# A change to a kernel

A Trainium2 kernel in raw Bass. Each change is traced through the code before it is run; then its result is given, and at the end why.

## The inputs

From the reference program:

~~~python
D_MODEL = 1024
BATCH = 1
SEQ = 2048
DEPTH = 2
DEC_BATCH = 8
DEC_SEQ = 1
PAST_LEN = 2048
PAGE_SIZE = 128
D_MIX = D_MODEL
A_HEADS = 8
A_KV_HEADS = 2
A_HEAD_DIM = 64
A_GROUP = A_HEADS // A_KV_HEADS
A_WIDTH = A_HEADS * A_HEAD_DIM
KV_WIDTH = A_KV_HEADS * A_HEAD_DIM
WINDOW = 128
BLOCK = 128
ROPE_THETA = 10000.0
B_WIDTH = D_MIX // 4
B_HEAD_DIM = 64
B_HEADS = B_WIDTH // B_HEAD_DIM
DECAY_LORA = 32
AAA_LORA = 32
B_SHIFT = 3 * B_WIDTH + DECAY_LORA + AAA_LORA
LNX_EPS = 1e-5 * 8 ** 2
C_WIDTH = D_MIX - A_WIDTH - B_WIDTH
C_BLOCKS = 4
C_BLOCK_DIM = C_WIDTH // C_BLOCKS
CONV_W = 4
LRU_C = 8.0
EPS = 1e-6
IN_SIZES = (A_WIDTH, KV_WIDTH, KV_WIDTH, A_WIDTH, B_SHIFT, B_WIDTH, C_WIDTH, C_WIDTH)
P_IN = sum(IN_SIZES)
IN_OFFSETS = tuple(int(o) for o in np.cumsum(IN_SIZES)[:-1])
B_OFFSETS = (B_WIDTH, 2 * B_WIDTH, 3 * B_WIDTH, 3 * B_WIDTH + DECAY_LORA)
kernel_name = "hymba_swa_rwkv7_rglru_step"
~~~

The reference program's inputs, by name, type and shape:

~~~text
x_prompt: float32 [1, 2048, 1024]
x_sample: float32 [8, 1, 1024]
c_prompt: float32 [1, 1024]
c_sample: float32 [8, 1024]
cache_swa_k: float32 [2, 8, 128, 2, 64]
cache_swa_v: float32 [2, 8, 128, 2, 64]
state_rwkv_shift: float32 [2, 8, 832]
state_rwkv_wkv: float32 [2, 8, 4, 64, 64]
state_lru_conv: float32 [2, 8, 3, 256]
state_lru_h: float32 [2, 8, 256]
norm_pre: float32 [2, 1024]
norm_post: float32 [2, 1024]
w_mod: float32 [2, 1024, 3072]
b_mod: float32 [2, 3072]
w_in: float32 [2, 1024, 2880]
w_out: float32 [2, 1024, 1024]
attn_sinks: float32 [2, 8]
rwkv_mu: float32 [2, 832]
rwkv_w0: float32 [2, 256]
rwkv_w_up: float32 [2, 32, 256]
rwkv_a0: float32 [2, 256]
rwkv_a_up: float32 [2, 32, 256]
rwkv_k_k: float32 [2, 256]
rwkv_k_a: float32 [2, 256]
rwkv_r_k: float32 [2, 4, 64]
rwkv_lnx_w: float32 [2, 256]
rwkv_lnx_b: float32 [2, 256]
lru_conv_w: float32 [2, 4, 256]
lru_conv_b: float32 [2, 256]
lru_gate_a_w: float32 [2, 4, 64, 64]
lru_gate_a_b: float32 [2, 256]
lru_gate_x_w: float32 [2, 4, 64, 64]
lru_gate_x_b: float32 [2, 256]
lru_lambda: float32 [2, 256]
~~~

## The kernel

This version passes the check below. Parts that the changes do not touch are left out, as marked.

~~~python
from contextlib import ExitStack
import numpy as np
import concourse.bass as bass
from concourse import mybir
ALU = mybir.AluOpType
ACT = mybir.ActivationFunctionType
F32 = mybir.dt.float32
BF16 = mybir.dt.bfloat16
AX_X = mybir.AxisListType.X
P = 128
D = 1024
KC = D // P
SEQ = 2048
NT = SEQ // P
DEPTH = 2
B = 8
HD = 64
HALF = HD // 2
HEADS = 8
KV = 2
CH = 64
NCH = P // CH
PAIRS = 2
# ... lines 24 to 33 left out
NEG = -1e30
# ... lines 35 to 50 left out
for _name, _n in (("perm", 128), ("stack", 64), ("rowb", 8), ("cos", 1), ("sin", 1)):
    DCST[_name] = (sum(n for _, n in DCST.values()), _n)
NDCST = sum(n for _, n in DCST.values())
def DONE(n):
    return n + 2
def BEFORE(n):
    return n + 1
# ... lines 58 to 70 left out
def over(ap, axis, count):
    v = ap.unsqueeze(axis)
    shape = list(v.shape)
    shape[axis] = count
    return v.to_broadcast(shape)
TILE_SEMS = """x_squared x_root xn_ready xT_lo xT_hi hT_lo hT_hi
 rk_mm wka_mm wka_out waT_mm v_mm rk_out pB_ready q_mm q_out xs_ready carried tw_ready lora_mm vbT_mm vst_ready
 sq_ready kksum_mm sgw_ready a_ready cum_ready exps_ready bonus_in bd_ready bonus_mm bonus_out
 gA_mm gB_mm ntn_ready q_init g_ready btT_mm bt_out
 xv_mm xv_out conv_ready lru_mm gates_ready lru_exps lru_t lru_root yC_ready kknorm
 gbc_mm gbc_out ga_mm ga_copied ga_out
 rope_ready qT_mm qT_ready
 s0_mm s1_mm neg0 neg1 exp0 exp1 den0 den1 pn0 pn1 pT0_mm pT1_mm pT0_act pT0_dve pT1_act pT1_dve pv0_mm pv_mm yA_ready window_moved
 y_mm y_sums y_root yn_ready ynT_mm yB_ready ytm_ready
 s_mm o0_mm o1_mm o_squared o_root o_ready""".split()
TILE_STEPS = {"inv_mm": 5, "inv_act": 5, "inv_dve": 5, "q_mm5": 5, "q_dve": 5, "rh_ready": 2, "rh_mm": 2, "u_mm": 2,
              "u_act": 2, "s_ready": 2, "sp_ready": 2}
ACT_SEMS = """kknorm lru_root hT_lo x_squared rk_out wka_out pB_ready q_out xv_out tw_ready sgw_ready a_ready
 exps_ready gbc_out inv_act bt_out gates_ready lru_exps qT_ready ga_copied ga_out exp0 exp1
 u_act pT0_act pT1_act o_squared hT_hi""".split()
# ... lines 91 to 100 stand in the diff
    return l * len(steps) + steps.index(step) + 1
DCHUNKS = [(128 * j, 128) for j in range(6)] + [(C_WA, 64), (C_KA, 128)] + [(C_Q + 128 * j, 128) for j in range(4)] + \
    [(C_XC, 128), (C_XC + 128, 128), (C_VA, 128), (C_GB, 128), (C_GB + 128, 128), (C_GC, 128), (C_GC + 128, 128)] + \
    [(C_GA + 128 * j, 128) for j in range(4)]
DGROUPS = ((C_R, 512, (0, 1, 2, 3)), (C_V, 448, (4, 5, 6, 7)), (C_Q, 512, (8, 9, 10, 11)), (C_VA, 384, (14, 12, 13)),
           (C_GB, 512, (15, 16, 17, 18)), (C_GA, 512, (19, 20, 21, 22)))
MODG = 3 * D // 512
MROW, MFOLD = (1, 2, 4, 6, 8, 10), (3, 5, 7, 9, 11, 12)
CG = 32
# ... lines 110 to 118 left out
def program(nc, d):
    with ExitStack() as ctx:
# ... lines 121 to 147 left out
        pB = sb("pB", [P, 7, P + 1])
        xs = sb("xs", [P, 7, P])
        yT = sb("yT", [P, KC, P])
        kT = sb("kT", [P, 2 * P])
        Vt = sb("Vt", [P, 2, P])
        RA = sb("RA", [P, 2056])
# ... lines 154 to 159 left out
        KB = sb("kb", [P, 2, 512])
# ... lines 161 to 166 left out
        S = sb("S", [P, 2, PAIRS, HD])
# ... lines 168 to 172 left out
        xcb = sb("xcb", [P, 2, P + 3])
        hcar = sb("hcar", [P, 2])
# ... lines 175 to 182 left out
        half = [slice(0, HD), slice(HD, P)]
# ... lines 184 to 186 left out
        stB = stBC[:, 0].rearrange("p c t -> p (c t)")
# ... lines 188 to 198 left out
        smp = {k: sem("d_" + k) for k in SAMPLE_SEMS}
        L = {k: sem("l_" + k) for k in (
            "const", "prm", "win", "win_rk", "win_wka", "win_v", "win_gb", "wout", "wmod0", "wmod1", "wmod2", "wmod3", "wmod4", "wmod5", "mod_mm", "modT_mm", "row_mm", "row_out", "act_head", "mod_act", "x2_in", "mod_out", "gpc", "gp_mm", "g0_mm", "g0_out",
            "gp_out", "sp1", "sp2", "sp3", "settled", "padded", "state", "x_in", "rope_in", "xr_in", "y_out",
            "dve_t", "c_in", "dve_x", "pool_t", "pool_x", "pool_w", "act_t", "dve_l", "zeros", "layer_end", "dve_d")}
# ... lines 204 to 209 left out
        KTs = RA[:, 0:B * (P + 1)].rearrange("p (a b) -> p a b", b=P + 1)
# ... lines 211 to 214 left out
        pj = view(23 * B, 23, B)
        dx = view(7 * B, 7, B)
        du, dv1, dkr, dkm, da, dw, dgr, dgi, dth, daa = (view(2 * B, 2, B) for _ in range(10))
        dq1, dq2, dkk, dyv, dbv = (view(2 * B) for _ in range(5))
# ... lines 219 to 226 left out
        drq = stA[:, 192:232].rearrange("p (c b) -> p c b", b=B)
# ... lines 228 to 232 left out
        ysp = yT[:, 4:6, :].rearrange("p a t -> p (a t)").rearrange("p (k b) -> p k b", b=CG)
        ys = ysp[:, :, 0:B]
# ... lines 235 to 238 left out
        def dcon(name):
            o, n = DCST[name]
            return dcst[0][:, o:o + n] if o < P else dcst[1][:, o - P:o - P + n]
# ... lines 242 to 252 left out
        def par(l, name, rows=P):
            o, n = PRM[name]
            return prm[0:rows, l, o:o + n]
# ... lines 256 to 264 left out
        PS = {k: ctx.enter_context(nc.psum_tensor(k, [P, 512], F32))
              for k in ("G0", "G1", "M0", "M1", "M2", "M3", "M4", "M5")}
        G0, G1, M0, M1, M2, M3, M4, M5 = PS["G0"], PS["G1"], PS["M0"], PS["M1"], PS["M2"], PS["M3"], PS["M4"], PS["M5"]
# ... lines 268 to 272 left out
        def _(sp):
            sp.sem_inc(L["y_out"], 16)
            sp.sem_inc(L["state"], 16)
# ... lines 276 to 299 left out
            for l in range(DEPTH):
# ... lines 301 to 306 left out
                def load_rope(i, n):
                    sp.wait_ge(s["rope_ready"], BEFORE(n))
                    sp.dma_start(rope[:, :], d["rope"][i]).then_inc(L["rope_in"], 16)
                def residual_and_store(i, n):
                    sp.wait_ge(s["y_mm"], DONE(n))
                    sp.dma_start(xr, rows(src, i)).then_inc(L["xr_in"], 16)
                    sp.wait_ge(s["o_ready"], DONE(n))
# ... lines 314 to 325 left out
                def load_keys():
                    for k in range(4):
                        sp.dma_start(KTs[:, 2 * k:2 * k + 2, 0:P], d["kc"][l][:, 2 * k:2 * k + 2, :]).then_inc(smp["kv_in"], 16)
# ... lines 329 to 348 left out
                if mixed:
# ... lines 350 to 356 left out
                    sp.wait_ge(s["y_mm"], DONE(m))
# ... lines 358 to 361 left out
                    sp.wait_ge(s["pv_mm"], DONE(m))
# ... lines 363 to 368 left out
                    sp.wait_ge(s["o_ready"], DONE(m))
                    sp.dma_start(rows(dst, m), ob).then_inc(L["y_out"], 16)
                    sp.wait_ge(L["mod_mm"], 48)
                else:
                    m = l * NT + NT - 1
                    load_small(m)
                    sp.wait_ge(s["y_mm"], DONE(m))
# ... lines 376 to 378 left out
                    sp.wait_ge(s["pv_mm"], DONE(m))
                    sp.dma_start(Vc, d["vc"][l]).then_inc(smp["kv_in"], 16)
                    sp.wait_ge(s["o_ready"], DONE(m))
# ... lines 382 to 390 left out
                if l < DEPTH - 1:
                    sp.wait_ge(smp["pe"], AT("proj_mm", l))
                    load_w_in(l + 1)
                sp.wait_ge(smp["dve"], AT("u", l))
                sp.wait_ge(smp["dve"], AT("qrows", l))
                sp.dma_start(d["ko_s"][l], drq[:, 0, :]).then_inc(smp["stored"], 16)
                sp.dma_start(d["vo_s"][l], pj[:, 14, :]).then_inc(smp["stored"], 16)
                sp.dma_start(d["shifto_s"][l], pj[:, 0:7, :]).then_inc(smp["stored"], 16)
                sp.dma_start(d["convo_s"][l], dcnew).then_inc(smp["stored"], 16)
                sp.wait_ge(smp["dve"], AT("s_new", l))
                sp.dma_start(d["wkvo_s"][l], dS).then_inc(smp["stored"], 16)
                sp.wait_ge(smp["dve"], AT("h_new", l))
                sp.dma_start(d["ho_s"][l], dh0).then_inc(smp["stored"], 16)
                if l < DEPTH - 1:
                    sp.wait_ge(smp["pe"], AT("o_mm", l))
# ... lines 406 to 409 left out
            sp.wait_ge(L["state"], DEPTH * 96 + 16)
# ... lines 411 to 413 left out
        def _(pe):
# ... lines 415 to 432 left out
            for l in range(DEPTH):
# ... lines 434 to 480 left out
                def sample_rows(g):
                    col, width, _ = DGROUPS[g]
                    column_groups((M0, M1)[g % 2][:, 0:width], dhp, lambda k: Win[:, k, col:col + width]).then_inc(L["row_mm"], 1)
# ... lines 484 to 493 left out
                def x_lo(m):
                    pe.wait_ge(s["xn_ready"], DONE(m))
                    pe.wait_ge(s["rk_out"], BEFORE(m))
# ... lines 497 to 504 left out
                def fill_rk(m, H):
                    pe.wait_ge(s["hT_hi"], DONE(m))
                    pe.wait_ge(s["gbc_out"], BEFORE(m))
# ... lines 508 to 510 left out
                def fill_wka(m, H):
                    pe.wait_ge(s["pT1_act"], BEFORE(m))
                    fill(M0, H, C_WA, 320, range(KC)).then_inc(s["wka_mm"], 1)
                def fill_v(m, H):
                    pe.wait_ge(s["yA_ready"], BEFORE(m))
                    channels(G1[:, 0:P], H, C_V, P)
                    pe.wait_ge(s["wka_out"], DONE(m))
                    pe.wait_ge(s["pT1_dve"], BEFORE(m))
                    pe.sem_inc(L["settled"], 1)
                    T(M1[0:64, 256:256 + P], wab[:, :]).then_inc(s["waT_mm"], 1)
                    channels(G1[:, P:2 * P], H, C_V + P, P).then_inc(s["v_mm"], 1)
                def front(m):
                    pe.wait_ge(s["xs_ready"], DONE(m))
                    pe.wait_ge(s["pT1_dve"], BEFORE(m))
                    T(M1[:, 0:P], xs[:, 4, :])
                    T(M1[:, P:2 * P], xs[:, 5, :]).then_inc(s["vbT_mm"], 1)
                    pe.wait_ge(s["tw_ready"], DONE(m))
                    pe.wait_ge(s["pT1_act"], BEFORE(m))
# ... lines 529 to 532 left out
                    last.then_inc(s["lora_mm"], 1)
                    pe.wait_ge(s["sq_ready"], DONE(m))
                    pe.wait_ge(s["ytm_ready"], BEFORE(m))
                    mm(M2[:, 0:256], ones, tmp, start=True, stop=True).then_inc(s["kksum_mm"], 1)
                def tile(n, b, ahead, next2):
# ... lines 538 to 560 left out
                    pe.wait_ge(s["bonus_in"], DONE(n))
                    pe.wait_ge(s["xv_out"], DONE(n))
                    mm(G1[:, 0:256], ones, bonv[:, :], start=True, stop=True).then_inc(s["bonus_mm"], 1)
# ... lines 564 to 566 left out
                    pe.wait_ge(s["o_ready"], BEFORE(n))
# ... lines 568 to 585 left out
                    last.then_inc(s["lru_mm"], 1)
                    fill(G0, H, C_Q, 512, range(7, KC)).then_inc(s["q_mm"], 1)
# ... lines 588 to 620 left out
                    if not ahead:
                        pe.wait_ge(smp["dve"], AT("sq", l))
# ... lines 623 to 631 left out
                    if not ahead:
                        pe.wait_ge(smp["dve"], AT("ms", l))
# ... lines 634 to 649 left out
                    scores(0, M3, M4).then_inc(s["s0_mm"], 1)
# ... lines 651 to 706 left out
                    scores(1, M0, M1).then_inc(s["s1_mm"], 1)
# ... lines 708 to 714 left out
                    outputs(0).then_inc(s["s_mm"], 1)
# ... lines 716 to 719 left out
                    probs(0, M3, M4).then_inc(s["pT0_mm"], 1)
                    solve(1)
                    pe.wait_ge(s["pn1"], DONE(n))
                    probs(1, M0, M1).then_inc(s["pT1_mm"], 1)
                    next_state(1)
                    outputs(1).then_inc(s["y_mm"], 1)
# ... lines 726 to 732 left out
                    values(1).then_inc(s["pv_mm"], 1)
# ... lines 734 to 764 left out
                    project(0, M5).then_inc(s["o0_mm"], 1)
# ... lines 766 to 777 left out
                    project(1, M4).then_inc(s["o1_mm"], 1)
# ... lines 779 to 818 left out
                for j in range(4):
                    last = channels(M4[:, P * j:P * j + P], hT[:, :, 0, :], C_GB + P * j, P)
# ... lines 821 to 823 left out
                    post_gain()
                pe.wait_ge(L["win"], (l + 1) * 48)
                with pe.Fori(0, NT // 2 - 1) as i:
                    tile(l * NT + 2 * i, 0, True, True)
                    tile(l * NT + 2 * i + 1, 1, True, True)
                tile(l * NT + NT - 2, 0, True, False)
# ... lines 830 to 837 stand in the diff
                        last = mm(o[:, B * k:B * k + B], lora[r, P * k:P * k + P], dtw[r, :], start=True, stop=True)
                last.then_inc(smp["pe"], 1)
                pe.wait_ge(smp["dve"], AT("kksq", l))
                mm(M2[:, 0:16], ones, dq1[:, :], start=True, stop=True).then_inc(smp["pe"], 1)
                pe.wait_ge(smp["dve"], AT("u", l))
                for c in range(2):
                    for r, o in zip(half, (M3, G1)):
                        last = mm(o[:, B * c:B * c + B], gatew[r, c, :], du[r, c, :], start=True, stop=True)
                last.then_inc(smp["pe"], 1)
# ... lines 847 to 870 stand in the diff
                pe.wait_ge(smp["dve"], AT("s_new", l))
                for u in range(16):
                    for r in range(2):
                        last = mm((M2, M3)[r][half[r], u:u + 1], S3[half[r], u, :], dx[half[r], u // 8, u % 8:u % 8 + 1],
                                  start=True, stop=True)
                last.then_inc(smp["pe"], 1)
                pe.wait_ge(smp["dve"], AT("y", l))
                mm(M0[:, 0:16], ones, dyv[:, :], start=True, stop=True).then_inc(smp["pe"], 1)
                pe.wait_ge(smp["dve"], AT("ysq", l))
                mm(M0[:, 16:32], ones, dq1[:, :], start=True, stop=True).then_inc(smp["pe"], 1)
                pe.wait_ge(smp["dve"], AT("pd", l))
                T(M1[0:8, 64:64 + P], pj[:, 14, :])
                mm(M1[0:8, 0:64], dcon("rowb")[0:64, :], dg64[0:64, :], start=True, stop=True)
                T(M5[:, 0:64], Pd[0:64, 0:P], 64).then_inc(smp["pe"], 1)
                pe.wait_ge(smp["dve"], AT("pt", l))
                mm(M2[:, 0:64], Vnd[0:8, :], Pnd[0:8, :], start=True, stop=False, skip_group_check=True)
                for b in range(B):
                    last = mm(M2[:, 8 * b:8 * b + 8], Vc[:, b, :], PTd[:, 8 * b:8 * b + 8], start=False, stop=True,
                              skip_group_check=True)
                last.then_inc(smp["pe"], 1)
                pe.wait_ge(smp["dve"], AT("ys", l))
                for h in range(2):
                    column_groups((G0, G1)[h], ysp, lambda k: Wout[:, k, 512 * h:512 * h + 512])\
                        .then_inc(L["row_mm"], 1)
                for h in range(2):
                    last = to_channels(orow[h], HEADG + l * (ROWS - HEADG) + len(DGROUPS) + h, M3, B, [(P * j, P, B * (4 * h + j)) for j in range(4)])
# ... lines 897 to 899 left out
                pe.wait_ge(smp["dve"], AT("osq", l))
                for k in range(KC):
                    last = mm(M4[:, 0:B], one, dsq[:, k, :], start=k == 0, stop=k == KC - 1)
# ... lines 903 to 906 left out
        def _(act):
# ... lines 908 to 935 left out
            for l in range(DEPTH):
# ... lines 937 to 955 left out
                def copy_rk(m):
                    act.wait_ge(s["rk_mm"], DONE(m))
                    act.wait_ge(s["carried"], BEFORE(m))
                    A(pB[:, 0:4, 1:P + 1], G0[:, :].rearrange("p (c t) -> p c t", c=4), ACT.Copy).then_inc(s["rk_out"], 1)
                def copy_wka(m):
                    act.wait_ge(s["wka_mm"], DONE(m))
                    A(qk[:, 512:640], M0[:, 64:192], ACT.Copy)
                    A(wab[:, :], M0[:, 0:64], ACT.Copy).then_inc(s["wka_out"], 1)
                    act.wait_ge(s["window_moved"], BEFORE(m))
                    A(Vt[:, 1, :], M0[:, 192:320], ACT.Copy)
                def copy_v(m):
# ... lines 967 to 969 left out
                    A(pB[:, 4:6, 1:P + 1], G1[:, 0:256].rearrange("p (c t) -> p c t", c=2), ACT.Copy).then_inc(s["pB_ready"], 1)
                def low_rank(m):
                    act.wait_ge(s["xs_ready"], DONE(m))
                    A(tw[0:32, :], xs[0:32, 6, :], ACT.Tanh)
                    A(tw[32:64, :], xs[32:64, 6, :], ACT.Copy).then_inc(s["tw_ready"], 1)
                def late_copy():
                    act.wait_ge(L["modT_mm"], 3)
                    A(modr[:, 16:24, :], M5[:, 0:72].rearrange("p (q b) -> p q b", q=8), ACT.Copy).then_inc(L["mod_act"], 1)
                def decays(m, between=None):
                    act.wait_ge(s["lora_mm"], DONE(m))
                    act.wait_ge(s["y_mm"], BEFORE(m))
                    act.wait_ge(s["ynT_mm"], BEFORE(m))
# ... lines 982 to 989 left out
                    A(kkv, M2[:, 0:256], ACT.Sqrt).then_inc(s["kknorm"], 1)
# ... lines 991 to 1004 left out
                def tile(n, b, ahead, next2):
# ... lines 1006 to 1008 left out
                    if b == 0:
                        act.wait_ge(s["gbc_out"], BEFORE(n))
                        act.wait_ge(L["g0_out"], l + 1)
                        act.wait_ge(s["o1_mm"], BEFORE(n))
                        A(yT[:, 4:8, :], stBC[:, 0], ACT.Copy)
                    act.wait_ge(s["xv_mm"], DONE(n))
                    act.wait_ge(s["conv_ready"], BEFORE(n))
                    A(xcb[:, :, 3:P + 3], G1[:, 0:256].rearrange("p (c t) -> p c t", c=2), ACT.Copy)\
                        .then_inc(s["xv_out"], 1)
                    act.wait_ge(s["lru_mm"], DONE(n))
# ... lines 1019 to 1026 left out
                    A(qk[:, 0:512], G0[:, :], ACT.Copy).then_inc(s["q_out"], 1)
# ... lines 1028 to 1055 left out
                    A(qT[:, :, :], M4[:, :].rearrange("p (c t) -> p c t", c=4), ACT.Copy).then_inc(s["qT_ready"], 1)
                    act.wait_ge(s["lru_t"], DONE(n))
                    A(lth, lth, ACT.Sqrt).then_inc(s["lru_root"], 1)
                    if not ahead:
                        act.wait_ge(smp["dve"], AT("ms", l))
# ... lines 1061 to 1066 left out
                    else:
                        act.wait_ge(s["o1_mm"], BEFORE(n))
# ... lines 1069 to 1073 left out
                    def exps(j, neg, done):
                        act.wait_ge(neg, DONE(n))
# ... lines 1076 to 1090 left out
                    A(PT[:, 0, :, :], M3[:, :].rearrange("p (k q) -> p k q", k=4), ACT.Copy).then_inc(s["pT0_act"], 1)
# ... lines 1092 to 1097 left out
                    else:
                        act.wait_ge(s["gbc_out"], BEFORE(n))
# ... lines 1100 to 1103 left out
                    A(PT[:, 0, :, :], M0[:, :].rearrange("p (k q) -> p k q", k=4), ACT.Copy).then_inc(s["pT1_act"], 1)
# ... lines 1105 to 1113 left out
                    if next2:
                        act.wait_ge(s["pv_mm"], DONE(n))
# ... lines 1116 to 1135 left out
                    A(RB[:, 512:1024] if ahead else yT[:, 0:4, :].rearrange("p k t -> p (k t)"), M4[:, :], ACT.Square, accum_out=small[:, 4:5]).then_inc(s["o_squared"], 1)
# ... lines 1137 to 1160 left out
                def late_row(g):
                    act.wait_ge(L["mod_mm"], 20 + 4 * g)
                    A(hrow[g], (M5, M4)[g][:, :], ACT.Copy).then_inc(L["mod_act"], 1)
                if l == 0:
                    late_row(0)
                low_rank(l * NT)
                if l == 0:
                    late_row(1)
                decays(l * NT, late_copy if l == 0 else None)
                with act.Fori(0, NT // 2 - 1) as i:
                    tile(l * NT + 2 * i, 0, True, True)
# ... lines 1172 to 1181 stand in the diff
                A(dtw[0:32, :], dx[0:32, 6, :], ACT.Tanh)
                A(dtw[32:64, :], dx[32:64, 6, :], ACT.Copy).then_inc(smp["act"], 1)
                act.wait_ge(smp["pe"], AT("lora_mm", l))
                for p in range(PAIRS):
                    A(dw[:, p, :], M0[:, B * p:B * p + B], ACT.Sigmoid, bias=par(l, "w0")[:, p:p + 1])
                    last = A(da[:, p, :], M1[:, B * p:B * p + B], ACT.Sigmoid, bias=par(l, "a0")[:, p:p + 1])
                last.then_inc(smp["act"], 1)
                act.wait_ge(smp["act"], AT("sig", l))
                A(dw[:, :, :], dw[:, :, :], ACT.Exp, scale=-DECAY).then_inc(smp["act"], 1)
                act.wait_ge(smp["pe"], AT("kk_mm", l))
                A(dkk[:, :], M2[:, 0:16], ACT.Sqrt).then_inc(smp["act"], 1)
                act.wait_ge(smp["pe"], AT("lru_mm", l))
                for i, (r, o) in enumerate(zip(half, (M3, G1))):
                    x = half[1 - i]
                    for c in range(2):
                        A(dgr[r, c, :], o[r, B * c:B * c + B], ACT.Sigmoid, bias=par(l, "gab")[r, c:c + 1])
                        last = A(dgi[r, c, :], o[x, B * c:B * c + B], ACT.Sigmoid, bias=gxs[x, c:c + 1])
                last.then_inc(smp["act"], 1)
                act.wait_ge(smp["act"], AT("gates", l))
                for c in range(2):
# ... lines 1202 to 1207 stand in the diff
                A(dm[0:64, 5:6], dm[0:64, 3:4], ACT.Exp)
                A(Pd[0:64, :], M1[0:64, 0:P + 1], ACT.Exp, bias=dm[0:64, 2:3], scale=SCALE,
                  accum_out=dm[0:64, 4:5]).then_inc(smp["act"], 1)
                act.wait_ge(smp["dve"], AT("lru_t", l))
                A(dth[:, :, :], dth[:, :, :], ACT.Sqrt, scale=-1.0).then_inc(smp["act"], 1)
                act.wait_ge(smp["dve"], AT("var", l))
                A(dq2[:, :], dq1[:, :], ACT.Sqrt).then_inc(smp["act"], 1)
# ... lines 1215 to 1220 left out
                act.wait_ge(smp["dve"], AT("oms", l))
# ... lines 1222 to 1225 left out
        def _(pool):
            for name in POOL_SEMS:
                pool.sem_inc(s[name], TILE_STEPS.get(name, 1))
            tt, ts = nc.gpsimd.tensor_tensor, nc.gpsimd.tensor_scalar
# ... lines 1230 to 1234 left out
            for l in range(DEPTH):
                def x_root(m):
# ... lines 1237 to 1239 left out
                    xlink(ts(small[:, 1:2], small[:, 0:1], D * EPS, None, ALU.add))
                    tt(small[:, 7:8], small[:, 1:2], minus, ALU.pow).then_inc(s["x_root"], 1)
                    xlink.end()
                def tile(n, next2):
# ... lines 1244 to 1252 left out
                    tt(Pm[:, 0], Pm[:, 0], over(small[:, 24:28], 2, 256), ALU.mult).then_inc(s["pn0"], 1)
# ... lines 1254 to 1256 left out
                    tt(Pm[:, 1], Pm[:, 1], over(small[:, 28:32], 2, 256), ALU.mult).then_inc(s["pn1"], 1)
# ... lines 1258 to 1271 left out
                if l == 0:
                    pool.wait_ge(L["prm"], 32 + 128 + 48)
                    pool.wait_ge(L["mod_act"], 3)
                    tt(mod[:, 16:24, :], modr[:, 16:24, :], over(par(0, "bmod")[:, 16:24], 2, 9), ALU.add).then_inc(L["gpc"], 1)
                    pool.wait_ge(L["gpc"], 1)
                    tt(gpc[:, :, :], mod[:, 16:24, :], over(par(0, "npost"), 2, 9), ALU.mult).then_inc(L["gpc"], 1)
# ... lines 1278 to 1282 left out
        def _(dve):
            for name in DVE_SEMS:
                dve.sem_inc(s[name], TILE_STEPS.get(name, 1))
            tt, stt, ts = nc.vector.tensor_tensor, nc.vector.scalar_tensor_tensor, nc.vector.tensor_scalar
            cp, red, rcp, ms = nc.vector.tensor_copy, nc.vector.tensor_reduce, nc.vector.reciprocal, nc.vector.memset
            ll = Link(dve, L["dve_l"], DVE_L)
            def pad(v):
                dve.wait_ge(L["act_head"], 1)
                ll(ms(v, 0.0))
                cp(v[:, :, 0:1 + B], cT[:, :, :]).then_inc(L["padded"], 1)
# ... lines 1293 to 1305 left out
            def cleared(l):
                dve.wait_ge(L["state"], l * 96 + 16)
# ... lines 1308 to 1314 left out
                cp(mk[:, 0:P], mkprev[:, 0, :]).then_inc(L["zeros"], 1)
                dve.wait_ge(L["zeros"], l + 1)
            def x_mean(m, src=xa[:, :]):
                dve.wait_ge(s["x_root"], DONE(m))
                ts(xa[:, :], src, small[:, 7:8], ROOT_D, ALU.mult, ALU.mult).then_inc(s["xn_ready"], 1)
            def modulation(l):
# ... lines 1321 to 1326 left out
                tt(gs[:, :, :], gs[:, :, :], over(par(l, "npre"), 2, 9), ALU.mult).then_inc(L["mod_out"], 1)
            cleared(0)
            for l in range(DEPTH):
                if l == 0:
                    x_mean(0)
                    for g in range(HEADG):
                        dve.wait_ge(L["mod_mm"], 4 * (g + 1))
                        cp(rowbuf[g % 2], (G0, G1)[g % 2][:, :]).then_inc(L["row_out"], 1)
# ... lines 1335 to 1338 left out
                if l > 0:
                    tt(gpc[:, :, :], mod[:, 16:24, :], over(par(l, "npost"), 2, 9), ALU.mult).then_inc(L["gpc"], 1)
                if l == 0:
                    for k in range(DEPTH):
# ... lines 1343 to 1348 left out
                        ts(spc[:, k, 4, :], spc[:, k, 3, :], 0.0, None, ALU.is_equal).then_inc(L["sp3"], 1)
# ... lines 1350 to 1360 left out
                        ts(spc[:, k, 9, :], spc[:, k, 8, :], -LRU_C, None, ALU.mult).then_inc(L["sp3"], 1)
# ... lines 1362 to 1371 left out
                def signal(ins, step):
                    ins.then_inc(smp["dve"], 1)
                    dve.wait_ge(smp["dve"], AT(step, l))
# ... lines 1375 to 1380 left out
                def copy_rows():
                    for g, (_, width, _) in enumerate(DGROUPS):
                        dve.wait_ge(L["row_mm"], l * (ROWS - HEADG) + (g + 1))
                        cp(srow[g % 2][:, 0:width], (M0, M1)[g % 2][:, 0:width]).then_inc(L["row_out"], 1)
# ... lines 1385 to 1389 left out
                def token_shift(m):
                    front.start(m)
                    dve.wait_ge(s["pB_ready"], DONE(m))
                    dve.wait_ge(s["bonus_out"], BEFORE(m))
# ... lines 1394 to 1397 left out
                    tt(xs[0:64, 6, :], xs[0:64, 6, :], pB[0:64, 6, 1:P + 1], ALU.add).then_inc(s["xs_ready"], 1)
                    dve.wait_ge(s["xs_ready"], DONE(m))
                    cp(pB[:, :, 0:1], pB[:, :, P:P + 1]).then_inc(s["carried"], 1)
                    dve.wait_ge(s["y_mm"], BEFORE(m))
                    front(tt(v3(kkr), xs[:, 2:4, :], over(par(l, "kk"), 2, P), ALU.mult))
                    tt(tmp, kkr, kkr, ALU.mult).then_inc(s["sq_ready"], 1)
                def operands(m):
# ... lines 1405 to 1410 left out
                    dve.wait_ge(s["kknorm"], DONE(m))
# ... lines 1412 to 1416 left out
                    tt(bonv[:, :], bonv[:, :], kmod, ALU.mult).then_inc(s["bonus_in"], 1)
# ... lines 1418 to 1423 left out
                def tile(n, b, ahead, next2):
# ... lines 1425 to 1442 left out
                    cp(xcb[:, :, 0:3], xcb[:, :, P:P + 3]).then_inc(s["conv_ready"], 1)
                    dve.wait_ge(s["bonus_mm"], DONE(n))
# ... lines 1445 to 1448 left out
                    dve.wait_ge(s["o_ready"], BEFORE(n))
# ... lines 1450 to 1460 left out
                    tt(Q[:, :, :], NW[:, 0], over(eye[:, :], 1, U), ALU.add).then_inc(s["q_init"], 1)
# ... lines 1462 to 1496 left out
                    if not ahead:
                        dve.wait_ge(smp["pe"], AT("ssq_mm", l))
# ... lines 1499 to 1502 left out
                    stt(lth, la2, 1.0, lth, ALU.add, ALU.mult).then_inc(s["lru_t"], 1)
# ... lines 1504 to 1520 left out
                    def sinks(j, neg):
# ... lines 1522 to 1524 left out
                        tt(small[:, 32 + 4 * j:36 + 4 * j], sk, m4, ALU.subtract).then_inc(neg, 1)
                    def denominators(j, ready, done):
# ... lines 1527 to 1529 left out
                        rcp(den, den).then_inc(done, 1)
# ... lines 1531 to 1540 left out
                    def state(m, ready, value):
# ... lines 1542 to 1568 left out
                    cp(PT[:, 1, :, :], M4[:, :].rearrange("p (k q) -> p k q", k=4)).then_inc(s["pT0_dve"], 1)
                    dve.wait_ge(s["pT1_mm"], DONE(n))
                    dve.wait_ge(s["pv0_mm"], DONE(n))
                    cp(PT[:, 1, :, :], M1[:, :].rearrange("p (k q) -> p k q", k=4)).then_inc(s["pT1_dve"], 1)
# ... lines 1573 to 1577 left out
                    link(ts(small[:, 48:52], small[:, 48:52], -1.0 / HD, None, ALU.mult))
                    for r, y in zip(half, y3):
                        last = tt(ytm[r], y, over(small[r, 48:52], 2, HD), ALU.add)
# ... lines 1581 to 1585 left out
                    stt(ytm[:, :, :], ytm[:, :, :], float(HD) ** 0.5, over(small[:, 56:60], 2, HD), ALU.mult, ALU.mult)\
                        .then_inc(s["yn_ready"], 1)
                    dve.wait_ge(s["pv_mm"], DONE(n))
                    dve.wait_ge(s["ga_out"], DONE(n))
                    dve.wait_ge(s["o1_mm"], BEFORE(n))
                    tt(yT[:, 0:4, :], G1[:, :].rearrange("p (c t) -> p c t", c=4),
                       stBC[:, b], ALU.mult).then_inc(s["yA_ready"], 1)
                    cp(kT[:, 0:P], kT[:, P:2 * P])
                    cp(Vt[:, 0, :], Vt[:, 1, :])
                    cp(mk[:, 0:P], mkprev[:, 1, :]).then_inc(s["window_moved"], 1)
# ... lines 1596 to 1601 left out
                    for m in range(NCH):
                        for h in range(2):
                            last = cp(v3(yb)[half[h], :, CH * m:CH * m + CH],
                                      M3[half[m], 0:256].rearrange("p (a k) -> p a k", k=P)[:, :, CH * h:CH * h + CH])
                    link(last)
                    for p in range(PAIRS):
                        last = ts(yb[:, P * p:P * p + P], yb[:, P * p:P * p + P], par(l, "lnw")[:, p:p + 1],
                                  par(l, "lnb")[:, p:p + 1], ALU.mult, ALU.add)
                    link(last)
                    link(tt(yb[:, :], yb[:, :], bonv[:, :], ALU.add))
                    tt(yT[:, 4:6, :], yT[:, 4:6, :], yb[:, :].rearrange("p (c t) -> p c t", c=2), ALU.mult)\
                        .then_inc(s["yB_ready"], 1)
                    if ahead:
                        token_shift(n + 1)
# ... lines 1616 to 1621 stand in the diff
                    dve.wait_ge(L["xr_in"], (n + 1) * 16)
                    tt(ob, ob, xr, ALU.add).then_inc(s["o_ready"], 1)
                    link.end()
                dve.wait_ge(s["xT_hi"], DONE(l * NT))
                x_mean(l * NT + 1, x2)
                dve.wait_ge(L["prm"], 32 + (l + 1) * 128 + 48)
                token_shift(l * NT)
                operands(l * NT)
                dve.wait_ge(L["g0_mm"], l + 1)
                cp(stBC[:, 0], M4[:, :].rearrange("p (c t) -> p c t", c=4)).then_inc(L["g0_out"], 1)
                if l == 0:
                    gains()
                with dve.Fori(0, NT // 2 - 1) as i:
                    tile(l * NT + 2 * i, 0, True, True)
# ... lines 1636 to 1643 stand in the diff
                cp(pj[0:64, 6, :], G0[0:64, 6 * B:7 * B])
                cp(pj[:, 0:6, :], G0[:, 0:6 * B].rearrange("p (c b) -> p c b", b=B))
                signal(cp(pj[:, 7:23, :], G0[:, 7 * B:23 * B].rearrange("p (c b) -> p c b", b=B)), "proj")
                dl(tt(dx[:, :, :], dshift[:, :, :], pj[:, 0:7, :], ALU.subtract))
                dl(tt(dx[:, :, :], dx[:, :, :], over(par(l, "mu"), 2, B), ALU.mult))
                signal(tt(dx[:, :, :], dx[:, :, :], pj[:, 0:7, :], ALU.add), "xs")
                cw, cb = par(l, "cw"), par(l, "cb")
                dl(tt(du[:, :, :], pj[:, 12:14, :], over(cw[:, 6:8], 2, B), ALU.mult))
                for k in range(3):
                    dl(tt(dv1[:, :, :], dconv[:, :, k, :], over(cw[:, 2 * k:2 * k + 2], 2, B), ALU.mult))
                    dl(tt(du[:, :, :], du[:, :, :], dv1[:, :, :], ALU.add))
                dl(tt(du[:, :, :], du[:, :, :], over(cb, 2, B), ALU.add))
                cp(dcnew[:, :, 0:2, :], dconv[:, :, 1:3, :])
                signal(cp(dcnew[:, :, 2, :], pj[:, 12:14, :]), "u")
# ... lines 1658 to 1673 stand in the diff
                dl(tt(dv1[:, :, :], dx[:, 0:2, :], over(par(l, "rk"), 2, B), ALU.mult))
                signal(tt(dq2[:, :], f2(dv1[:, :, :]), f2(dkm[:, :, :]), ALU.mult), "bonus_in")
                dve.wait_ge(smp["act"], AT("kknorm", l))
                dl(ts(dkk[:, :], dkk[:, :], 1e-12, None, ALU.max))
# ... lines 1678 to 1697 stand in the diff
                dl(stt(dm[0:64, 1:2], dm[0:64, 0:1], SCALE, par(l, "dsink", 64), ALU.mult, ALU.max))
                ts(dm[0:64, 2:3], dm[0:64, 1:2], -1.0, None, ALU.mult)
                signal(tt(dm[0:64, 3:4], par(l, "dsink", 64), dm[0:64, 1:2], ALU.subtract), "neg")
                dve.wait_ge(smp["pe"], AT("y_mm", l))
                cp(dyv[half[0], :], M2[half[0], 0:16])
                signal(cp(dyv[half[1], :], M3[half[1], 0:16]), "y")
                dve.wait_ge(smp["act"], AT("lru_exps", l))
                dl(tt(dv1[:, :, :], daa[:, :, :], daa[:, :, :], ALU.mult))
                signal(stt(dth[:, :, :], dv1[:, :, :], 1.0, dth[:, :, :], ALU.add, ALU.mult), "lru_t")
                dve.wait_ge(smp["pe"], AT("mean_mm", l))
                dl(stt(dyv[:, :], M0[:, 0:16], -1.0 / HD, dyv[:, :], ALU.mult, ALU.add))
                signal(tt(dq1[:, :], dyv[:, :], dyv[:, :], ALU.mult), "ysq")
                dve.wait_ge(smp["act"], AT("exp", l))
                dl(tt(dm[0:64, 4:5], dm[0:64, 4:5], dm[0:64, 5:6], ALU.add))
                dl(rcp(dm[0:64, 4:5], dm[0:64, 4:5]))
                dl(ts(Pd[0:64, :], Pd[0:64, :], dm[0:64, 4:5], None, ALU.mult))
                signal(ts(dg64[0:64, :], ident[0:64, 0:64], Pd[0:64, P:P + 1], None, ALU.mult), "pd")
                dve.wait_ge(smp["pe"], AT("var_mm", l))
                signal(ts(dq1[:, :], M0[:, 16:32], 1.0 / HD, LNX_EPS, ALU.mult, ALU.add), "var")
# ... lines 1717 to 1720 left out
                signal(tt(dh0[:, :, :], dh0[:, :, :], dgi[:, :, :], ALU.add), "h_new")
                dve.wait_ge(smp["pe"], AT("pt_mm", l))
                cp(PTd[:, :], M5[:, 0:64])
                cp(Pnd[0:8, :], M1[0:8, 0:64])
                signal(cp(Vnd[0:8, :], M1[0:8, 64:64 + P]), "pt")
                dve.wait_ge(smp["act"], AT("silu", l))
                tt(ys[:, 6:8, :], dh0[:, :, :], dsg[:, 2:4, :], ALU.mult)
                dve.wait_ge(smp["act"], AT("yroot", l))
                dl(rcp(dq2[:, :], dq2[:, :]))
                dl(tt(dyv[:, :], dyv[:, :], dq2[:, :], ALU.mult))
                yv3 = dyv[:, :].rearrange("p (c b) -> p c b", b=B)
                dl(tt(yv3, yv3, over(par(l, "lnw"), 2, B), ALU.mult))
                dl(tt(yv3, yv3, over(par(l, "lnb"), 2, B), ALU.add))
                dl(tt(dyv[:, :], dyv[:, :], dbv[:, :], ALU.add))
                tt(ys[:, 4:6, :], yv3, dsg[:, 0:2, :], ALU.mult)
# ... lines 1736 to 1739 left out
                dve.wait_ge(smp["pe"], AT("pv_mm", l))
# ... lines 1741 to 1747 left out
                for h in range(2):
                    dve.wait_ge(L["row_mm"], l * (ROWS - HEADG) + (len(DGROUPS) + h + 1))
                    cp(orow[h], (G0, G1)[h][:, :]).then_inc(L["row_out"], 1)
                dve.wait_ge(smp["pe"], AT("o_mm", l))
# ... lines 1752 to 1763 left out
def _lay_out(inp):
# ... lines 1765 to 1775 left out
    q, ka, va, ga, pb, gb, xc, gc = (w[:, :, o[k]:o[k + 1]] for k in range(8))
# ... lines 1777 to 1820 left out
    neg = np.full((P, P), NEG, f)
# ... lines 1822 to 1825 left out
    cos, sin = np.cos(ang).astype(f), np.sin(ang).astype(f)
    a["rope"] = np.concatenate([cos, sin], axis=1)[:SEQ].reshape(NT, P, 64)
    perm = ident[(i // HD) * HD + (i % HD + HALF) % HD]
# ... lines 1829 to 1867 left out
~~~

## The check

Each version is built for the chip and then run in the instruction-level simulator with its race detector on. The run must end, and the outputs must be finite and agree with the reference within bounds. A version can fail by a data race, a semaphore race, a deadlock, NaN or inf, wrong values, a read of memory that it has not written, or a refusal by the build. The simulator fills memory that was never written with NaN and refuses most reads of bytes that still belong to an earlier tile.

## Change 1, to the kernel above

~~~diff
--- before.py
+++ after.py
@@ -91,10 +91,10 @@
 PE_SEMS = [k for k in TILE_SEMS + list(TILE_STEPS) if k.endswith("_mm") or k in ("xT_lo", "xT_hi", "q_mm5")]
 POOL_SEMS = "x_root y_root o_root pn0 pn1 sp_ready".split()
 DVE_SEMS = [k for k in TILE_SEMS + list(TILE_STEPS) if k not in PE_SEMS + ACT_SEMS + POOL_SEMS]
-PE_STEPS = """ssq_mm proj_mm perm_mm lora_mm kk_mm lru_mm vb_mm bonus_mm sa_mm s_mm y_mm mean_mm var_mm pt_mm pv_mm o_mm
+PE_STEPS = """ssq_mm proj_mm lora_mm kk_mm lru_mm vb_mm perm_mm bonus_mm sa_mm s_mm y_mm mean_mm var_mm pt_mm pv_mm o_mm
  ossq_mm""".split()
 ACT_STEPS = """root silu tw sig w kknorm gates lru_exps exp lru_root yroot oroot""".split()
-DVE_STEPS = """sq ms h proj xs u kksq qrows bonus_in skk bonus s_new neg y lru_t ysq pd var h_new pt ys osq oms""".split()
+DVE_STEPS = """sq ms h proj xs u kksq bonus_in skk qrows bonus s_new neg y lru_t ysq pd var h_new pt ys osq oms""".split()
 SAMPLE_SEMS = ("pe", "act", "dve", "x_s", "in_small", "kv_in", "stored")
 def AT(step, l):
     steps = next(x for x in (PE_STEPS, ACT_STEPS, DVE_STEPS) if step in x)
@@ -830,8 +830,6 @@
                 tile(l * NT + NT - 1, 1, False, False)
                 one = con("reset")[:, 1:2].to_broadcast([P, P])
                 pe.wait_ge(s["o1_mm"], BEFORE((l + 1) * NT))
-                pe.wait_ge(smp["dve"], AT("proj", l))
-                mm(M5[:, 0:5 * B], dcon("perm"), pj[:, 7:12, :], start=True, stop=True).then_inc(smp["pe"], 1)
                 pe.wait_ge(smp["act"], AT("tw", l))
                 for k in range(2):
                     for r, o in zip((slice(0, LORA), slice(LORA, 2 * LORA)), (M0, M1)):
@@ -847,24 +845,25 @@
                 units = [(u + 8 * (r ^ w), r) for w in range(2) for u in range(8) for r in range(2)]
                 pe.wait_ge(smp["in_small"], (l + 1) * 80)
                 pe.wait_ge(smp["dve"], AT("xs", l))
+                pe.wait_ge(smp["act"], AT("sig", l))
                 for u, r in units:
-                    last = mm((M4, G0)[u // 8][half[r], HD * (u % 8):HD * (u % 8) + HD],
+                    last = mm((M0, G0)[u // 8][half[r], HD * (u % 8):HD * (u % 8) + HD],
                               dx[half[r], 4 + u // 8, u % 8:u % 8 + 1].to_broadcast([HD, HD]), dcon("stack")[half[r], :],
                               start=True, stop=True)
                 last.then_inc(smp["pe"], 1)
+                mm(M1[:, 0:5 * B], dcon("perm"), pj[:, 7:12, :], start=True, stop=True).then_inc(smp["pe"], 1)
                 pe.wait_ge(smp["dve"], AT("bonus_in", l))
                 mm(M5[:, 64:80], ones, dq2[:, :], start=True, stop=True).then_inc(smp["pe"], 1)
                 pe.wait_ge(smp["dve"], AT("skk", l))
-                pe.wait_ge(smp["act"], AT("gates", l))
                 pe.wait_ge(smp["act"], AT("kknorm", l))
                 pe.wait_ge(smp["kv_in"], (l + 1) * 96)
                 S3 = dS.rearrange("p (u v) -> p u v", v=HD)
                 for u, r in units:
-                    last = mm((M2, M3)[u // 8][half[r], HD * (u % 8):HD * (u % 8) + HD],
+                    last = mm((M2, M4)[u // 8][half[r], HD * (u % 8):HD * (u % 8) + HD],
                               dkk[half[r], u:u + 1].to_broadcast([HD, HD]), S3[half[r], u, :], start=True, stop=True)
                 last.then_inc(smp["pe"], 1)
                 pe.wait_ge(smp["dve"], AT("qrows", l))
-                pe.wait_ge(smp["act"], AT("sig", l))
+                pe.wait_ge(smp["act"], AT("gates", l))
                 for b in range(B):
                     last = mm(M1[0:64, 0:P + 1], stB[:, 64 * b:64 * b + 64], KTs[:, b, :], start=b == 0, stop=b == B - 1)
                 last.then_inc(smp["pe"], 1)
@@ -1172,10 +1171,6 @@
                     tile(l * NT + 2 * i + 1, 1, True, True)
                 tile(l * NT + NT - 2, 0, True, False)
                 tile(l * NT + NT - 1, 1, False, False)
-                act.wait_ge(s["o_ready"], DONE(l * NT + NT - 1))
-                for out, carry in ((d["k_p"], kT[:, 0:P]), (d["v_p"], Vt[:, 0, :]), (d["shift_p"], pB[:, :, 0]),
-                                   (d["wkv_p"], S[:, 0, :, :]), (d["conv_p"], xcb[:, :, 0:3]), (d["h_p"], hcar[:, :])):
-                    act.dma_start(out[l], carry, allow_slow_non_contiguous=out is d["shift_p"]).then_inc(L["state"], 16)
                 act.wait_ge(smp["dve"], AT("proj", l))
                 A(dsg[:, :, :], pj[:, 15:23, :], ACT.Silu).then_inc(smp["act"], 1)
                 act.wait_ge(smp["dve"], AT("xs", l))
@@ -1202,6 +1197,10 @@
                     A(dth[:, c, :], dgr[:, c, :], ACT.Tanh, scale=spc[:, l, 9, c:c + 1])
                     last = A(daa[:, c, :], dgr[:, c, :], ACT.Exp, scale=spc[:, l, 9, c:c + 1])
                 last.then_inc(smp["act"], 1)
+                act.wait_ge(s["o_ready"], DONE(l * NT + NT - 1))
+                for out, carry in ((d["k_p"], kT[:, 0:P]), (d["v_p"], Vt[:, 0, :]), (d["shift_p"], pB[:, :, 0]),
+                                   (d["wkv_p"], S[:, 0, :, :]), (d["conv_p"], xcb[:, :, 0:3]), (d["h_p"], hcar[:, :])):
+                    act.dma_start(out[l], carry, allow_slow_non_contiguous=out is d["shift_p"]).then_inc(L["state"], 16)
                 if mixed:
                     load_small(l + 1)
                 act.wait_ge(smp["dve"], AT("neg", l))
@@ -1616,6 +1615,9 @@
                         operands(n + 1)
                     else:
                         copy_rows()
+                    if ahead:
+                        residual(n)
+                def residual(n):
                     dve.wait_ge(s["o_root"], DONE(n))
                     stt(ob[:, 0:512], M5[:, :], small[:, 60:61], gp[:, 0:512], ALU.mult, ALU.mult)
                     link(stt(ob[:, 512:1024], M4[:, :], small[:, 60:61], gp[:, 512:1024], ALU.mult, ALU.mult))
@@ -1636,8 +1638,6 @@
                     tile(l * NT + 2 * i + 1, 1, True, True)
                 tile(l * NT + NT - 2, 0, True, False)
                 tile(l * NT + NT - 1, 1, False, False)
-                dve.wait_ge(s["o_ready"], BEFORE((l + 1) * NT))
-                dl(ms(ysp, 0.0))
                 dve.wait_ge(smp["in_small"], (l + 1) * 80)
                 dve.wait_ge(smp["pe"], AT("proj_mm", l))
                 dl(ms(pj[:, 6, :], 0.0))
@@ -1658,16 +1658,8 @@
                 f2 = lambda v: v.rearrange("p c b -> p (c b)")
                 dl(tt(dkr[:, :, :], dx[:, 2:4, :], over(par(l, "kk"), 2, B), ALU.mult))
                 signal(tt(dq1[:, :], f2(dkr[:, :, :]), f2(dkr[:, :, :]), ALU.mult), "kksq")
-                dve.wait_ge(smp["pe"], AT("perm_mm", l))
-                dl(ts(drq[:, :, :], pj[:, 7:12, :], dcon("cos"), None, ALU.mult))
-                dl(stt(drq[:, :, :], M5[:, 0:5 * B].rearrange("p (c b) -> p c b", b=B), dcon("sin"), drq[:, :, :],
-                       ALU.mult, ALU.add))
-                cp(KTs[:, :, P:P + 1], drq[:, 0, :].unsqueeze(2))
-                dl(ms(stB[:, :], 0.0))
-                for g in range(KV):
-                    for c in range(4):
-                        last = cp(stB[HD * g:HD * g + HD, 4 * g + c:512:72], drq[HD * g:HD * g + HD, 1 + c, :])
-                signal(last, "qrows")
+                residual(l * NT + NT - 1)
+                dl(ms(ysp, 0.0))
                 dve.wait_ge(smp["act"], AT("w", l))
                 dl(stt(dkm[:, :, :], da[:, :, :], -1.0, over(par(l, "ka"), 2, B), ALU.add, ALU.mult))
                 dl(stt(dkm[:, :, :], dkm[:, :, :], 1.0, dx[:, 2:4, :], ALU.add, ALU.mult))
@@ -1678,20 +1670,30 @@
                 dl(rcp(dkk[:, :], dkk[:, :]))
                 dl(tt(dkk[:, :], dkk[:, :], f2(dkr[:, :, :]), ALU.mult))
                 signal(tt(f2(da[:, :, :]), f2(da[:, :, :]), dkk[:, :], ALU.mult), "skk")
+                dve.wait_ge(smp["pe"], AT("perm_mm", l))
+                dl(ts(drq[:, :, :], pj[:, 7:12, :], dcon("cos"), None, ALU.mult))
+                dl(stt(drq[:, :, :], M1[:, 0:5 * B].rearrange("p (c b) -> p c b", b=B), dcon("sin"), drq[:, :, :],
+                       ALU.mult, ALU.add))
+                cp(KTs[:, :, P:P + 1], drq[:, 0, :].unsqueeze(2))
+                dl(ms(stB[:, :], 0.0))
+                for g in range(KV):
+                    for c in range(4):
+                        last = cp(stB[HD * g:HD * g + HD, 4 * g + c:512:72], drq[HD * g:HD * g + HD, 1 + c, :])
+                signal(last, "qrows")
                 S3, A3, Sw = (v.rearrange("p (u v) -> p u v", v=HD) for v in (dS, dT1, dSw))
                 ab, kb = f2(da[:, :, :]), f2(dkm[:, :, :])
                 m3 = lambda m: m[:, :].rearrange("p (u v) -> p u v", v=HD)
                 dve.wait_ge(smp["kv_in"], (l + 1) * 96)
                 tt(Sw, S3, over(f2(dw[:, :, :]), 2, HD), ALU.mult)
                 dve.wait_ge(smp["pe"], AT("vb_mm", l))
-                tt(A3[:, 0:8], m3(M4), over(kb[:, 0:8], 2, HD), ALU.mult)
+                tt(A3[:, 0:8], m3(M0), over(kb[:, 0:8], 2, HD), ALU.mult)
                 dl(tt(A3[:, 8:16], m3(G0), over(kb[:, 8:16], 2, HD), ALU.mult))
                 dl(tt(Sw, Sw, A3, ALU.add))
                 dve.wait_ge(smp["pe"], AT("bonus_mm", l))
                 signal(tt(dbv[:, :], M5[:, 64:80], f2(dx[:, 4:6, :]), ALU.mult), "bonus")
                 dve.wait_ge(smp["pe"], AT("sa_mm", l))
                 tt(A3[:, 0:8], m3(M2), over(ab[:, 0:8], 2, HD), ALU.mult)
-                dl(tt(A3[:, 8:16], m3(M3), over(ab[:, 8:16], 2, HD), ALU.mult))
+                dl(tt(A3[:, 8:16], m3(M4), over(ab[:, 8:16], 2, HD), ALU.mult))
                 signal(tt(S3, Sw, A3, ALU.subtract), "s_new")
                 dve.wait_ge(smp["pe"], AT("s_mm", l))
                 dl(red(dm[0:64, 0:1], M1[0:64, 0:P + 1], AX_X, ALU.max))
~~~

### Trace

1. Hunks in order.
 - Step lists: `perm_mm` goes after `vb_mm` in PE_STEPS; `qrows` goes after `skk` in DVE_STEPS.
 - PE: the early perm matmul into M5 and its `proj` wait go.
 - PE: vb goes to M0/G0 with a new `sig` wait. Perm follows into M1. The sa products go to M2/M4, and the `gates` wait moves from before sa to before `s_mm`, replacing `sig` there.
 - ACT: the `o_ready` wait and six carry DMAs (`state`) move from before `silu` to after `lru_exps`.
 - DVE: the tail of `tile` becomes `residual(n)`, called at once when `ahead`.
 - DVE: the `o_ready` wait and `ms(ysp, 0.0)` leave the front of the sample section.
 - DVE: `residual(l * NT + NT - 1)` and the memset take the place of the rotary block, which moves after `skk`; perm is read from M1.
 - DVE: reads of M4 become M0, and reads of M3 become M4.

2. Step numbering. PE program order is now lora, kk, lru, vb, perm, bonus, sa, s. The list reads `proj_mm lora_mm kk_mm lru_mm vb_mm perm_mm bonus_mm sa_mm s_mm`, with perm index 6, so AT is 7 for l = 0 and 24 for l = 1 (17 steps). Each of these increments once in that order. DVE order is kksq, bonus_in, skk, qrows, bonus, s_new, and DVE_STEPS lists the same. Every wait names the value its own step produces.

3. Does removing the PE `proj` wait leave lora unguarded? It waits for `tw`. ACT issues `tw` after waiting on `xs`, which DVE signals after `proj`. The M0/M1 copies in `copy_rows` precede those on DVE, and `signal` waits for its own increment. Lora therefore starts after those copies. Perm reads `pj[:, 7:12, :]`, written by the copy signalled as `proj`; the `xs` wait before vb covers it.

4. Is the last tile's output safe until the late residual? o0 and o1 sit in M5 and M4. Between them and the residual, the printed sample steps of PE write: lora to M0/M1, kk to M2, lru to M3/G1, vb to M0/G0, perm to M1. None is M4 or M5. The first M5 write is `M5[:, 64:80]` after `bonus_in`, signalled on DVE after `residual` in program order. The first M4 write is sa, after `skk`, later still. The residual's M4/M5 reads feed `ob`, then the add. The old perm target M5 would have overwritten the first half; M1 avoids that.

5. Banks for vb: M0 and G0. M0 holds lora results read by ACT at `sig`; vb now waits for `sig`. G0 holds proj, copied by DVE before `xs`; vb waits for that. DVE reads M0 and G0 after `vb_mm`. The next M0 writer is mean_mm, waiting for `y`, signalled after `s_new`, whose operands pass through the linked A3 chain. That closes the M0 reuse.

6. Perm in M1. ACT's read of M1 for `da` is the last half of `sig`, awaited before vb. DVE reads `M1[:, 0:5 * B]`, 40 columns, then signals `qrows`; `s_mm` waits for `qrows` before writing M1. Dropping `sig` before `s_mm` loses nothing, since PE already waited for it. Perm and s_mm both use `start=True` on their first write, so the accumulate bits from earlier groups are cleared, as the Trainium skill's PSUM page describes.

7. sa in M2/M4 and the gates wait. M2 holds kk; PE waits for `kknorm`. M3 holds lru results, no longer written by sa. The next M3 writer is y_mm, after PE has waited for `gates` before `s_mm`. G1's next writer is the output row product after `ys`, later again. DVE reads M2 and M4 before `s_new`; y_mm to M2 waits for `s_new`. The ossq write to M4 waits for `osq`. No bank has two engines at once here.

8. Can the later `o_ready` close a cycle? Last tile of layer 0: n = 15, DONE is 17. The residual waits for `o_root` and `xr_in` at 16·16 = 256. SP issues the xr load after `y_mm`, then waits for `o_ready`. Before the residual, DVE needs `in_small`, `proj_mm`; SP's printed `load_small(m)`, in the `else` branch for layer 1, comes before its `y_mm` wait. PE needs `tw` for lora, and ACT reaches `tw` with no `o_ready` wait now. ACT waits for `o_ready` only after `lru_exps`, which needs lru_mm from `u`. DVE waits for `w` after the residual, and ACT produces `w` without it. SP's waits in the unseen lines before `o_ready` likely need no later step. `kv_in` is awaited by DVE and PE only after the residual. No cycle appears.

9. Carry DMAs. They read kT, Vt, pB, S, xcb, hcar later than before, while sample work runs. Formerly they were issued after `o_ready` and then ran unfenced beside the same sample writes, with `cleared` waiting for `state` at `l * 96 + 16`. Any overlap of a sample buffer with a carry would have raced already. Six increments of 16 still make 96 per layer.

10. Does early sample work overwrite `ob` or `xr`? The stored `ob` was read by SP's DMA after `o_ready` with the sample writes unfenced, so those writes did not overlap `ob`. `xr` is different: its last reader is the add inside the residual, and pj, dx, du, dkr, dq1, dtw, dsg may now be written before it. The lines placing `xr` and `view` are left out, so this stays undecided; nothing printed shows an overlap.

11. The memset of `ysp`, yT blocks 4 and 5. PE's o1 reads yT; `o_root` depends on the squared outputs, and the residual waits for `o_root`, so PE has finished. ACT's scratch for the last tile is `yT[:, 0:4, :]`, apart from blocks 4 and 5. The writes to `ys` come later behind the linked memset.

12. Names in `residual`: it is defined beside `tile` before any call, and uses s, M4, M5, small, gp, ob, xr, link. The removed `o_ready` wait concerned DVE itself; `link.end()` still closes the chain. Where `link` and `gp` are bound is not printed. `dl` uses another semaphore than `link` by its separate name, so interleaving them keeps the counts apart as far as shown.

13. Weighing: no race, wrong count or cycle follows from the printed lines. The riskiest new access is the delayed read of M4/M5, closed by the `bonus_in` and `skk` waits on PE; the residual doubt is the unseen location of `xr`. The forecast is a pass.

Verdict before the run: it passes the check (chance of passing: 77 in 100).

### Result

The version passed the check.

## Why change 1 passed

A near version failed with a data race:

~~~text
PsumBankConflict: PSUM bank conflict (core 0): DVE READ(M5) and the earlier PE WRITE(M5) both use PSUM bank 7, partitions 0-31, and nothing orders them: the earlier instruction is PE instruction #6738 and engine DVE is only synchronized with PE instructions through #6737.
Prior Instruction I-3011 :  PE Matmult wait:S[d_dve]>=8 out=[dt.float32@M5_set+64:[[512, 128], [1, 16]]] in=[dt.float32@stBC_set+928:[[1024, 128], [1, 16]], dt.float32@cst_set+128:[[704, 128], [1, 128]]] start_tensor_calc=True stop_tensor_calc=True tile_size=(128, 128) tile_position=(0, 0)  update:S[d_pe]++1
[cut]
~~~

From that version to this one:

~~~diff
--- before.py
+++ after.py
@@ -852,6 +852,5 @@
                               start=True, stop=True)
                 last.then_inc(smp["pe"], 1)
-                pe.wait_ge(s["o_ready"], DONE(l * NT + NT - 1))
-                mm(M5[:, 0:5 * B], dcon("perm"), pj[:, 7:12, :], start=True, stop=True).then_inc(smp["pe"], 1)
+                mm(M1[:, 0:5 * B], dcon("perm"), pj[:, 7:12, :], start=True, stop=True).then_inc(smp["pe"], 1)
                 pe.wait_ge(smp["dve"], AT("bonus_in", l))
                 mm(M5[:, 64:80], ones, dq2[:, :], start=True, stop=True).then_inc(smp["pe"], 1)
@@ -865,5 +864,5 @@
                 last.then_inc(smp["pe"], 1)
                 pe.wait_ge(smp["dve"], AT("qrows", l))
-                pe.wait_ge(smp["act"], AT("sig", l))
+                pe.wait_ge(smp["act"], AT("gates", l))
                 for b in range(B):
                     last = mm(M1[0:64, 0:P + 1], stB[:, 64 * b:64 * b + 64], KTs[:, b, :], start=b == 0, stop=b == B - 1)
@@ -1674,5 +1673,5 @@
                 dve.wait_ge(smp["pe"], AT("perm_mm", l))
                 dl(ts(drq[:, :, :], pj[:, 7:12, :], dcon("cos"), None, ALU.mult))
-                dl(stt(drq[:, :, :], M5[:, 0:5 * B].rearrange("p (c b) -> p c b", b=B), dcon("sin"), drq[:, :, :],
+                dl(stt(drq[:, :, :], M1[:, 0:5 * B].rearrange("p (c b) -> p c b", b=B), dcon("sin"), drq[:, :, :],
                        ALU.mult, ALU.add))
                 cp(KTs[:, :, P:P + 1], drq[:, 0, :].unsqueeze(2))
~~~

The easiest place to break was the rotary read, which now comes after `skk` on DVE. By then PE may already have issued the next product, `mm(M5[:, 64:80], ones, dq2[:, :], ...)`, which waits only for `bonus_in`.

The near version put perm in M5, so the two shared a bank. Its message names that product: output `M5_set+64`, 16 columns, wait `d_dve>=8`, which is `bonus_in` at l = 0. DVE was synchronized only through PE #6737, likely perm, while the product is #6738. The DVE side is not printed; it is likely `stt(drq[:, :, :], M5[:, 0:5 * B]...`, since the `dbv` read waits for `bonus_mm` and the residual's M5 reads come before `bonus_in` on DVE. Columns 0-39 and 64-79 are disjoint. The deciding rule, in the message and in the Trainium skill's PSUM page, goes by bank and partitions.

Here perm goes to `M1[:, 0:5 * B]`. M1's next writer, the `s_mm` group, follows `pe.wait_ge(smp["dve"], AT("qrows", l))`, and `qrows` is signalled after the read. ACT's earlier reads of M1 are closed by the `sig` wait before vb. The residual's M5 reads precede `bonus_in` in DVE order, so the product cannot overtake them. Behaviour on a chip: not run.

The trace in hindsight. The forecast was right. Step 6 decided it: "`s_mm` waits for `qrows` before writing M1". Recounted, `perm_mm` is 7 and 24 with 17 steps, and `bonus_in` is 8, matching the message. Step 4 saw that perm in M5 would destroy an output half, but no step named the near fault, the bonus product meeting the late rotary read in one bank.

Steps 8, 10 and 12 rested partly on left-out lines: SP's waits before `o_ready`, the place of `xr`, and the binding of `link` and `gp`. The pass settles all three for the simulator: no deadlock, no overlap reported, and the names resolve.

To carry over. When a PSUM read is moved later on its engine, check every product that PE may issue into the same bank before that read is signalled, even at disjoint columns.
